# A change to a kernel

A Trainium2 kernel in Tile. Each change is traced through the code before it is run; then its result is given, and at the end why.

## The inputs

From the reference program:

~~~python
D_MODEL = 2048
BATCH = 1
SEQ = 256
DEPTH = 1
GRID_W = 64
CTX_LEN = 256
D_CONV = 2048
CONV_WIDTH = 31
D_RNN = 2048
RNN_BLOCKS = 16
RNN_BW = D_RNN // RNN_BLOCKS
SHORT_CONV = 4
LRU_C = 8.0
EPS = 1e-6
SPLITS = [D_CONV, 2 * D_CONV, 3 * D_CONV, 3 * D_CONV + D_RNN, 3 * D_CONV + 2 * D_RNN,
          3 * D_CONV + 2 * D_RNN + D_MODEL]
D_IN = 3 * D_CONV + 2 * D_RNN + 2 * D_MODEL
RX0 = 3 * D_CONV
RX1 = RX0 + D_RNN
kernel_name = "hybrid_conformer_rglru_dit_block"
_drawn_inputs = setup_inputs
def setup_inputs(seed: int = 0) -> dict:
    key = jax.random.key(seed)
    ks = jax.random.split(key, 24)
    f32 = jnp.float32
    nrm = lambda k, shape, s: jax.random.normal(k, shape, f32) * s
    a0 = jax.random.uniform(ks[20], (DEPTH, 2, D_RNN), f32, 0.9, 0.999)
    s0 = a0 ** (1.0 / LRU_C)
    return {
        "x": nrm(ks[0], (BATCH, SEQ, D_MODEL), 1.0),
        "c": nrm(ks[1], (BATCH, D_MODEL), 1.0),
        "ctx": nrm(ks[2], (BATCH, CTX_LEN, D_MODEL), 1.0),
        "c_ctx": nrm(ks[3], (D_MODEL,), 1.0),
        "w_ada": nrm(ks[4], (DEPTH, D_MODEL, 3 * D_MODEL), 0.5 * D_MODEL ** -0.5),
        "b_ada": nrm(ks[5], (DEPTH, 3 * D_MODEL), 0.01),
        "norm_g": 1.0 + nrm(ks[6], (DEPTH, D_MODEL), 0.05),
        "w_in": nrm(ks[7], (DEPTH, D_MODEL, D_IN), D_MODEL ** -0.5),
        "b_in": nrm(ks[8], (DEPTH, D_IN), 0.01),
        "conv_dw": nrm(ks[9], (DEPTH, CONV_WIDTH, D_CONV), CONV_WIDTH ** -0.5),
        "conv_dw_b": nrm(ks[10], (DEPTH, D_CONV), 0.01),
        "conv_ln_g": 1.0 + nrm(ks[11], (DEPTH, D_CONV), 0.05),
        "conv_ln_b": nrm(ks[12], (DEPTH, D_CONV), 0.01),
        "w_conv_out": nrm(ks[13], (DEPTH, D_CONV, D_MODEL), D_CONV ** -0.5),
        "rnn_conv": nrm(ks[14], (DEPTH, 2, SHORT_CONV, D_RNN), SHORT_CONV ** -0.5),
        "rnn_conv_b": nrm(ks[15], (DEPTH, 2, D_RNN), 0.01),
        "rnn_w_r": nrm(ks[16], (DEPTH, 2, RNN_BLOCKS, RNN_BW, RNN_BW), RNN_BW ** -0.5),
        "rnn_b_r": nrm(ks[17], (DEPTH, 2, D_RNN), 0.01),
        "rnn_w_i": nrm(ks[18], (DEPTH, 2, RNN_BLOCKS, RNN_BW, RNN_BW), RNN_BW ** -0.5),
        "rnn_b_i": nrm(ks[19], (DEPTH, 2, D_RNN), 0.01),
        "rnn_lam": jnp.log(s0) - jnp.log1p(-s0),
        "w_rnn_out": nrm(ks[21], (DEPTH, D_RNN, D_MODEL), D_RNN ** -0.5),
        "w_o": nrm(ks[22], (DEPTH, D_MODEL, D_MODEL), D_MODEL ** -0.5),
        "final_g": 1.0 + nrm(ks[23], (D_MODEL,), 0.05),
    }
def setup_inputs(seed=0):
    import zlib
    import numpy as np
    out = dict(_drawn_inputs(seed))
    spreads = {}
    factors = {'b_ada': 4.516,
     'norm_g': 3.827,
     'b_in': 6.527,
     'conv_dw_b': 8.0,
     'conv_ln_g': 8.0,
     'conv_ln_b': 61.501,
     'rnn_conv_b': 7.09,
     'rnn_b_r': 64.0,
     'rnn_b_i': 51.813}
    for name, (base, spread) in spreads.items():
        noise = np.random.default_rng([zlib.crc32(name.encode()), seed]).standard_normal(out[name].shape)
        drawn = base * np.exp(spread * noise) if base else spread * noise
        out[name] = __import__('jax').numpy.asarray(drawn.astype(out[name].dtype))
    for name, factor in factors.items():
        out[name] = (out[name] * factor).astype(out[name].dtype)
    return out
~~~

## The kernel

This version passes the check below.

~~~python
from collections import deque
from contextlib import ExitStack
import concourse.bass as bass
import concourse.tile as tile
from concourse import mybir
from concourse._compat import with_exitstack
F32 = mybir.dt.float32
F32R = mybir.dt.float32r
AF = mybir.ActivationFunctionType
ALU = mybir.AluOpType
PSUM = bass.MemoryType.PSUM
ADD, MUL, SUB = ALU.add, ALU.mult, ALU.subtract
P = 128
KT = 16
T = 256
GW = 64
CW = 31
NEARLY = 6
XRB = 5
EPS = 1e-6
BUD_XR, BUD_ZR, BUD, BUD_LN = 10.5, 3.0, 3.0, 2.6
BA, BG, BZC, BXR, BZR, BGC, BGR = 0, 16, 32, 48, 64, 80, 96
_PCOLS = {}
_n = 0
for _name, _w in (("b_in", 112), ("b_ada", 96), ("norm_g", 32), ("dw", KT * CW), ("dwb", KT), ("lng", KT),
                  ("lnb", KT), ("rconv", 2 * 4 * KT), ("rcb", 2 * KT), ("br", 2 * KT), ("bi", 2 * KT),
                  ("lam", 2 * KT), ("fg", KT), ("sel", 2), ("cc", 2 * KT)):
    _PCOLS[_name] = (_n, _w)
    _n += _w
NPAR = _n
def block_order():
    seq = [("in", BXR + m) for m in range(NEARLY, KT)]
    seq += [("in", BZR + m) for m in range(KT)]
    seq += [("in", BGR + m) for m in range(KT)]
    for m in range(KT):
        seq += [("in", BA + m), ("in", BG + m)]
    seq += [("rnn", m) for m in range(KT)]
    seq += [("in", BZC + m) for m in range(KT)]
    seq += [("in", BGC + m) for m in range(KT)]
    seq += [("conv", m) for m in range(KT)]
    seq += [("o", m) for m in range(KT)]
    return seq
@with_exitstack
def block_kernel(ctx, tc, xcat, par, wada, wearly, wall, wgate, out):
    nc = tc.nc
    V, A, PE, SP = nc.vector, nc.scalar, nc.tensor, nc.sync
    const = ctx.enter_context(tc.tile_pool(name="const", bufs=1))
    wraw_p = ctx.enter_context(tc.tile_pool(name="wraw", bufs=4))
    whl_p = ctx.enter_context(tc.tile_pool(name="whl", bufs=4))
    ps = ctx.enter_context(tc.tile_pool(name="ps", bufs=6, space=PSUM))
    ps1 = ctx.enter_context(tc.tile_pool(name="ps1", bufs=1, space=PSUM))
    def psum(name):
        return ps.tile([P, 512], F32, tag="b", name=name)
    pt = const.tile([P, NPAR], F32, name="pt")
    SP.dma_start(out=pt, in_=par)
    def pc(name, i, n=1):
        a, w = _PCOLS[name]
        return pt[:, a + i:a + i + n]
    def pall(name):
        a, w = _PCOLS[name]
        return pt[:, a:a + w]
    ones = const.tile([P, P], F32, name="ones")
    V.memset(ones, 1.0 / 2048.0)
    epst = const.tile([P, 1], F32, name="epst")
    V.memset(epst, EPS)
    csil = const.tile([P, KT, 32], F32, name="csil")
    V.memset(csil, 0.0)
    A.activation(out=csil[:, :, 0:2], in_=pall("cc").rearrange("p (k v) -> p k v", v=2), func=AF.Silu)
    sh2 = const.tile([P, KT, 2], F32, name="sh2")
    sc2 = const.tile([P, KT, 2], F32, name="sc2")
    gth = const.tile([P, KT, 2], F32, name="gth")
    hbin = const.tile([P, 112], F32, name="hbin")
    V.tensor_scalar(out=hbin, in0=pall("b_in"), scalar1=0.5, scalar2=None, op0=MUL)
    hdw = pall("dw")
    V.tensor_scalar(out=hdw, in0=hdw, scalar1=0.5, scalar2=None, op0=MUL)
    hbr = const.tile([P, 2 * KT], F32, name="hbr")
    V.tensor_scalar(out=hbr, in0=pall("br"), scalar1=0.5, scalar2=None, op0=MUL)
    hbi = const.tile([P, 2 * KT], F32, name="hbi")
    V.tensor_scalar(out=hbi, in0=pall("bi"), scalar1=0.5, scalar2=None, op0=MUL)
    m4sp = const.tile([P, 2 * KT], F32, name="m4sp")
    p2sp = const.tile([P, 2 * KT], F32, name="p2sp")
    sp_a = const.tile([P, 2 * KT], F32, name="sp_a")
    sp_b = const.tile([P, 2 * KT], F32, name="sp_b")
    sp_c = const.tile([P, 2 * KT], F32, name="sp_c")
    lam = pall("lam")
    A.activation(out=sp_a, in_=lam, func=AF.Abs)
    A.activation(out=sp_a, in_=sp_a, func=AF.Exp, scale=-1.0)
    V.tensor_scalar(out=sp_b, in0=sp_a, scalar1=2.0, scalar2=None, op0=ADD)
    V.reciprocal(out=sp_b, in_=sp_b)
    V.tensor_tensor(out=sp_a, in0=sp_a, in1=sp_b, op=MUL)
    V.tensor_tensor(out=sp_b, in0=sp_a, in1=sp_a, op=MUL)
    V.tensor_scalar(out=sp_c, in0=sp_b, scalar1=1.0 / 17, scalar2=1.0 / 15, op0=MUL, op1=ADD)
    for d in (13, 11, 9, 7, 5, 3, 1):
        V.tensor_tensor(out=sp_c, in0=sp_c, in1=sp_b, op=MUL)
        V.tensor_scalar(out=sp_c, in0=sp_c, scalar1=1.0 / d, scalar2=None, op0=ADD)
    V.tensor_tensor(out=sp_c, in0=sp_c, in1=sp_a, op=MUL)
    V.tensor_scalar(out=sp_a, in0=lam, scalar1=-1.0, scalar2=0.0, op0=MUL, op1=ALU.max)
    V.scalar_tensor_tensor(out=sp_c, in0=sp_c, scalar=2.0, in1=sp_a, op0=MUL, op1=ADD)
    V.tensor_scalar(out=m4sp, in0=sp_c, scalar1=-4.0, scalar2=None, op0=MUL)
    V.tensor_scalar(out=p2sp, in0=sp_c, scalar1=2.0, scalar2=None, op0=MUL)
    xh = const.tile([P, KT, 2, T], F32R, name="xh")
    xl = const.tile([P, KT, 2, T], F32R, name="xl")
    hp = const.tile([P, 2 * KT, T], F32, name="hp")
    hbuf, p2 = hp[:, :KT, :], hp[:, KT:, :]
    xr_ = hp.rearrange("p (k s) t -> p k (s t)", s=2)
    def split(hi, lo, src):
        A.activation(out=hi, in_=src, func=AF.Copy)
        V.tensor_tensor(out=lo, in0=src, in1=hi.bitcast(F32), op=SUB)
    def load(src):
        raw = wraw_p.tile([P, 1024], F32, tag="raw", name="raw")
        SP.dma_start(out=raw, in_=src)
        return raw
    def wsplit(raw):
        hi = whl_p.tile([P, 1024], F32R, tag="whi", name="whi")
        lo = whl_p.tile([P, 1024], F32R, tag="wlo", name="wlo")
        split(hi, lo, raw)
        return hi, lo
    def rsqrt(dst, tmp, src):
        A.activation(out=dst, in_=src, func=AF.Sqrt, bias=epst)
        V.reciprocal(out=dst, in_=dst)
        V.tensor_tensor(out=tmp, in0=dst, in1=dst, op=MUL)
        V.scalar_tensor_tensor(out=tmp, in0=src, scalar=EPS, in1=tmp, op0=ADD, op1=MUL)
        V.tensor_scalar(out=tmp, in0=tmp, scalar1=-0.5, scalar2=1.5, op0=MUL, op1=ADD)
        V.tensor_tensor(out=dst, in0=dst, in1=tmp, op=MUL)
    def ada_mms(acc, raw, rnd):
        for i in range(2):
            k = 2 * rnd + i
            q = k % 4
            PE.matmul(out=acc[32 * q:32 * q + 32, :], lhsT=csil[:, k, :], rhs=raw[:, 512 * i:512 * i + 512],
                      start=(k < 4), stop=(k >= 12), tile_position=(0, 32 * q))
    def ada_fin(acc, row_p, g):
        row = row_p.tile([P, 512], F32, tag="row", name="row")
        V.tensor_copy(row, acc)
        tp = ps1.tile([P, 4, 2], F32, tag="tp", name="tp")
        for i in range(4):
            PE.matmul(out=tp[:, i, :], lhsT=row[:, 128 * i:128 * i + 128], rhs=pall("sel"), start=True, stop=True)
        j, grp = g % 4, g // 4
        dst = (sh2, sc2, gth)[grp][:, 4 * j:4 * j + 4, :]
        V.tensor_tensor(out=dst, in0=tp, in1=pc("b_ada", 8 * g, 8).rearrange("p (k v) -> p k v", v=2), op=ADD)
        if grp == 1:
            V.scalar_tensor_tensor(out=dst, in0=dst, scalar=1.0,
                                   in1=pc("norm_g", 8 * j, 8).rearrange("p (k v) -> p k v", v=2),
                                   op0=ADD, op1=MUL)
        if grp == 2:
            V.tensor_scalar(out=dst, in0=dst, scalar1=0.5, scalar2=None, op0=MUL)
    def mm3(acc, first, last, triples):
        n = len(triples)
        for i, (w, x) in enumerate(triples):
            PE.matmul(out=acc, lhsT=w, rhs=x, start=(first and i == 0), stop=(last and i == n - 1))
    acc0 = [psum(f"xr{m}") for m in range(NEARLY)]
    with ExitStack() as st:
        sp = st.enter_context(tc.tile_pool(name="start", bufs=1))
        ada_p = st.enter_context(tc.tile_pool(name="ada", bufs=8))
        row_p = st.enter_context(tc.tile_pool(name="row", bufs=2))
        def ada_chunk(g):
            acc = ps1.tile([P, 512], F32, tag="ada", name="ada")
            for rnd in range(8):
                raw = ada_p.tile([P, 1024], F32, tag="ada", name="adaraw")
                SP.dma_start(out=raw, in_=wada[g, rnd])
                ada_mms(acc, raw, rnd)
            ada_fin(acc, row_p, g)
        for i in range(4):
            SP.dma_start(out=xr_[:, 4 * i:4 * i + 4, :], in_=xcat[:, 4 * i:4 * i + 4, :])
        ms = ps1.tile([P, 512], F32, tag="tp", name="ms")
        for k in range(KT):
            sq = row_p.tile([P, 512], F32, tag="sq", name="sq")
            A.activation(out=sq, in_=xr_[:, k, :], func=AF.Square)
            PE.matmul(out=ms, lhsT=ones, rhs=sq, start=(k == 0), stop=(k == KT - 1))
        rinv = sp.tile([P, 512], F32, name="rinv")
        rtmp = sp.tile([P, 512], F32, name="rtmp")
        rms = sp.tile([P, 512], F32, name="rms")
        V.tensor_copy(rms, ms)
        rsqrt(rinv, rtmp, rms)
        for j in range(4):
            ada_chunk(j)
            ada_chunk(4 + j)
            wt = [load(wearly[j, i]) for i in range(NEARLY // 2)]
            for k in range(4 * j, 4 * j + 4):
                xk = xr_[:, k, :]
                V.tensor_tensor(out=xk, in0=xk, in1=rinv, op=MUL)
                for s in range(2):
                    V.tensor_scalar(out=xk[:, T * s:T * s + T], in0=xk[:, T * s:T * s + T],
                                    scalar1=sc2[:, k, 1 - s:2 - s], scalar2=sh2[:, k, 1 - s:2 - s],
                                    op0=MUL, op1=ADD)
                split(xh[:, k].rearrange("p s t -> p (s t)"), xl[:, k].rearrange("p s t -> p (s t)"), xk)
            for i in range(NEARLY // 2):
                hi, lo = wsplit(wt[i])
                for b in range(2):
                    m = 2 * i + b
                    tr3 = []
                    for kk in range(4):
                        c = 512 * b + 128 * kk
                        k = 4 * j + kk
                        tr3 += [(hi[:, c:c + 128], xh[:, k]), (hi[:, c:c + 128], xl[:, k])]
                    for kk in range(4):
                        c = 512 * b + 128 * kk
                        tr3 += [(lo[:, c:c + 128], xh[:, 4 * j + kk])]
                    mm3(acc0[m].rearrange("p (s t) -> p s t", s=2), j == 0, j == 3, tr3)
    seq = block_order()
    NS = len(seq)
    raws, parts = {}, {}
    def stage_load(s):
        if s < NS:
            raws[s] = [load(wall[s, h]) for h in range(2)]
    def stage_split(s, h):
        if s < NS:
            parts[s, h] = wsplit(raws[s][h])
    def block_mms(s, acc, movh, movl, half):
        hi, lo = parts.pop((s, half))
        tr3 = []
        for kk in range(8):
            k = 8 * half + kk
            w = hi[:, 128 * kk:128 * kk + 128]
            tr3 += [(w, movh(k)), (w, movl(k))]
        for kk in range(8):
            tr3 += [(lo[:, 128 * kk:128 * kk + 128], movh(8 * half + kk))]
        mm3(acc, half == 0, half == 1, tr3)
    both = (lambda k: xh[:, k], lambda k: xl[:, k])
    lat = (lambda k: xh[:, k, 1, :], lambda k: xl[:, k, 1, :])
    ctxp = (lambda k: xh[:, k, 0, :], lambda k: xl[:, k, 0, :])
    side = deque()
    carry = [0.0]
    def run_side(budget):
        carry[0] += budget
        while side and carry[0] > 0:
            cost, f = side.popleft()
            f()
            carry[0] -= cost
        if not side:
            carry[0] = min(carry[0], 0.0)
    ph1 = ExitStack()
    rp = ph1.enter_context(tc.tile_pool(name="rnn", bufs=2))
    XR, GW_, HU = {}, {}, {}
    emitted = [-1]
    have_h, have_z = set(), set()
    def seg(t, d):
        v = t.rearrange("p (s t) -> p s t", s=2)
        return v if d == 0 else v[:, ::-1, :]
    def tap(d, j, m):
        return pc("rconv", (d * 4 + j) * KT + m)
    def r_evac(m, acc):
        while emitted[0] < 2 * (m - XRB) + 2:
            run_side(0.5)
        xr = XR[m] = rp.tile([P, 2, T], F32, tag="xr", name="xr", bufs=XRB)
        A.activation(out=xr, in_=acc.rearrange("p (s t) -> p s t", s=2), func=AF.Identity,
                     bias=pc("b_in", BXR + m))
        for h in (2 * m, 2 * m + 1):
            r_tick(h)
        if m == KT - 1:
            for h in range(2 * KT, 2 * KT + 5):
                r_tick(h)
    def r_first(h):
        m, d = h // 2, h % 2
        xc = rp.tile([P, 512], F32, tag="xc", name="xc", bufs=5)
        HU[h] = {"xc": xc}
        A.activation(out=seg(xc, d), in_=XR[m], func=AF.Identity, scale=tap(d, 0 if d else 3, m),
                     bias=pc("rcb", d * KT + m))
        if d == 0:
            gw = GW_[m] = rp.tile([P, 512], F32, tag="gw", name="gw", bufs=1)
            SP.dma_start(out=gw, in_=wgate[m])
    def r_tap(h, j):
        m, d = h // 2, h % 2
        xr, xc = XR[m], seg(HU[h]["xc"], d)
        if d == 0:
            o, i, w = xc[:, :, j:], xr[:, :, :T - j], tap(0, 3 - j, m)
        else:
            o, i, w = xc[:, :, :T - j], xr[:, :, j:], tap(1, j, m)
        V.scalar_tensor_tensor(out=o, in0=i, scalar=w, in1=o, op0=MUL, op1=ADD)
    def r_split_hi(h):
        m, d = h // 2, h % 2
        u = HU[h]
        u["ch"] = rp.tile([P, 512], F32R, tag="ch", name="ch", bufs=2)
        u["cl"] = rp.tile([P, 512], F32R, tag="cl", name="cl", bufs=2)
        A.activation(out=u["ch"], in_=u["xc"], func=AF.Copy)
    def r_split_g(m):
        gh = rp.tile([P, 512], F32R, tag="gh", name="gh", bufs=1)
        gl = rp.tile([P, 512], F32R, tag="gl", name="gl", bufs=1)
        split(gh, gl, GW_[m])
        GW_[m] = (gh, gl)
    def r_split_lo(h):
        u = HU[h]
        V.tensor_tensor(out=u["cl"], in0=u["xc"], in1=u["ch"].bitcast(F32), op=SUB)
    def r_gates(h):
        m, d = h // 2, h % 2
        u = HU[h]
        gh, gl = GW_[m]
        ch, cl = u["ch"], u["cl"]
        u["tr"] = rp.tile([P, 512], F32, tag="tr", name="tr", bufs=4)
        u["ti"] = rp.tile([P, 512], F32, tag="ti", name="ti", bufs=3)
        u["a"] = rp.tile([P, 512], F32, tag="a", name="a", bufs=2)
        i = h % 2 * KT + m
        for q, dst, hb in ((0, u["tr"], hbr), (1, u["ti"], hbi)):
            acc = psum("gate")
            c = 128 * (2 * d + q)
            mm3(acc, True, True, [(gh[:, c:c + 128], ch), (gh[:, c:c + 128], cl), (gl[:, c:c + 128], ch)])
            A.activation(out=dst, in_=acc, func=AF.Tanh, scale=0.5, bias=hb[:, i:i + 1])
        A.activation(out=u["a"], in_=u["tr"], func=AF.Exp, scale=m4sp[:, i:i + 1], bias=m4sp[:, i:i + 1])
        A.activation(out=u["tr"], in_=u["tr"], func=AF.Tanh, scale=p2sp[:, i:i + 1], bias=p2sp[:, i:i + 1])
        if d == 1:
            for g in (h - 1, h):
                A.activation(out=HU[g]["tr"], in_=HU[g]["tr"], func=AF.Sqrt)
    def r_mul(h, i):
        u = HU[h]
        if i == 0:
            V.scalar_tensor_tensor(out=u["tr"], in0=u["a"], scalar=1.0, in1=u["tr"], op0=ADD, op1=MUL)
        elif i == 1:
            V.scalar_tensor_tensor(out=u["ti"], in0=u["ti"], scalar=1.0, in1=u["xc"], op0=ADD, op1=MUL)
        else:
            V.tensor_tensor(out=u["ti"], in0=u["ti"], in1=u["tr"], op=MUL)
    def r_scan(h):
        u = HU[h]
        r = (lambda t: t) if h % 2 == 0 else (lambda t: t[:, ::-1])
        V.tensor_tensor_scan(out=r(u["tr"]), data0=r(u["a"]), data1=r(u["ti"]), initial=0.0, op0=MUL, op1=ADD)
    def r_sum(h):
        m = h // 2
        f, b = HU.pop(h - 1)["tr"], HU.pop(h)["tr"]
        del XR[m], GW_[m]
        have_h.add(m)
        if m not in have_z:
            V.tensor_tensor(out=hbuf[:, m], in0=f[:, T:], in1=b[:, :T], op=ADD)
        else:
            hs = rp.tile([P, T], F32, tag="hs", name="hs", bufs=1)
            V.tensor_tensor(out=hs, in0=f[:, T:], in1=b[:, :T], op=ADD)
            hz_product(m, hs)
    def hz_product(m, other):
        V.scalar_tensor_tensor(out=other, in0=other, scalar=0.25, in1=hbuf[:, m], op0=MUL, op1=MUL)
        split(xh[:, m, 0, :], xl[:, m, 0, :], other)
    def r_tick(t):
        s5, s3, s2, s1 = (x if 0 <= x < 2 * KT else None for x in (t - 5, t - 3, t - 2, t - 1))
        def add(x, cost, f, *args):
            if x is not None:
                side.append((cost, lambda: f(x, *args)))
        add(s2, 0.0, r_split_hi)
        add(s5, 0.66, r_mul, 0)
        add(s1, 0.66, r_tap, 1)
        add(s5, 0.66, r_mul, 1)
        add(s1, 0.66, r_tap, 2)
        add(s5, 0.6, r_mul, 2)
        add(s1, 0.66, r_tap, 3)
        add(s5, 0.6, r_scan)
        add(s2, 0.6, r_split_lo)
        if s5 is not None and s5 % 2:
            add(s5, 1.2, r_sum)
        add(s3, 0.0, r_gates)
        if s2 is not None and s2 % 2 == 0:
            side.append((0.6, lambda: r_split_g(s2 // 2)))
        if t < 2 * KT:
            side.append((0.0, lambda: r_first(t)))
        side.append((0.0, lambda: emitted.__setitem__(0, t)))
    def evac_zr(m, acc):
        tz = rp.tile([P, T], F32, tag="tz", name="tz", bufs=2)
        zz = hbuf[:, m] if m not in have_h else rp.tile([P, T], F32, tag="hs", name="zz", bufs=1)
        A.activation(out=tz, in_=acc, func=AF.Tanh, scale=0.5, bias=hbin[:, BZR + m:BZR + m + 1])
        A.activation(out=zz, in_=acc, func=AF.Identity, bias=pc("b_in", BZR + m))
        V.scalar_tensor_tensor(out=zz, in0=tz, scalar=1.0, in1=zz, op0=ADD, op1=MUL)
        have_z.add(m)
        if m in have_h:
            hz_product(m, zz)
    def slot(s, mov, N, budget):
        acc = psum(f"acc{s}")
        view = acc[:, :N] if N == T else acc.rearrange("p (s t) -> p s t", s=2)
        stage_load(s + 2)
        for h in range(2):
            block_mms(s, view, *mov, h)
            stage_split(s + 1, h)
            run_side(budget / 2)
        return acc if N == 512 else acc[:, :N]
    s = 0
    stage_load(0)
    for h in range(2):
        stage_split(0, h)
    stage_load(1)
    for m in range(NEARLY):
        r_evac(m, acc0[m])
    for m in range(NEARLY, KT):
        r_evac(m, slot(s, both, 512, BUD_XR))
        s += 1
    for m in range(KT):
        evac_zr(m, slot(s, lat, T, BUD_ZR))
        s += 1
    for m in range(KT):
        acc = slot(s, lat, T, BUD)
        A.activation(out=p2[:, m], in_=acc, func=AF.Tanh, scale=0.5, bias=hbin[:, BGR + m:BGR + m + 1])
        s += 1
    run_side(1e9)
    ph1.close()
    ph2 = ExitStack()
    cp = ph2.enter_context(tc.tile_pool(name="conv", bufs=1))
    tp2 = ph2.enter_context(tc.tile_pool(name="ctmp", bufs=2))
    vb = hbuf
    cv = cp.tile([P, KT, T], F32, name="cv")
    zc = cp.tile([P, KT, T], F32, name="zc")
    tgc = vb
    av = {}
    def conv_ops(ms):
        ops = []
        def first(m):
            A.activation(out=cv[:, m], in_=vb[:, m], func=AF.Identity,
                         scale=hdw[:, m * CW + 15:m * CW + 16], bias=pc("dwb", m))
        def tapop(m, j):
            d = j - 15
            n = GW - abs(d)
            o0, i0 = max(0, -d), max(0, d)
            o = cv[:, m].rearrange("p (r c) -> p r c", c=GW)[:, :, o0:o0 + n]
            i = vb[:, m].rearrange("p (r c) -> p r c", c=GW)[:, :, i0:i0 + n]
            V.scalar_tensor_tensor(out=o, in0=i, scalar=hdw[:, m * CW + j:m * CW + j + 1], in1=o, op0=MUL, op1=ADD)
        for m in ms:
            ops.append((0.0, lambda m=m: first(m)))
        for j in range(CW):
            if j != 15:
                for m in ms:
                    ops.append((0.37, lambda m=m, j=j: tapop(m, j)))
        return ops
    def evac_a(m, acc):
        av[m] = tp2.tile([P, T], F32, tag="av", name="av")
        A.activation(out=av[m], in_=acc, func=AF.Identity, bias=pc("b_in", BA + m))
    def evac_g(m, acc):
        tg = tp2.tile([P, T], F32, tag="tg", name="tg")
        A.activation(out=tg, in_=acc, func=AF.Tanh, scale=0.5, bias=hbin[:, BG + m:BG + m + 1])
        V.scalar_tensor_tensor(out=vb[:, m], in0=tg, scalar=1.0, in1=av.pop(m), op0=ADD, op1=MUL)
    for m in range(KT):
        evac_a(m, slot(s, lat, T, BUD))
        s += 1
        evac_g(m, slot(s, lat, T, BUD))
        if m % 2:
            side.extend(conv_ops((m - 1, m)))
        s += 1
    for m in range(KT):
        acc = slot(s, ctxp, T, BUD)
        V.scalar_tensor_tensor(out=p2[:, m], in0=p2[:, m], scalar=1.0, in1=acc, op0=ADD, op1=MUL)
        s += 1
    for m in range(KT):
        acc = slot(s, lat, T, BUD)
        A.activation(out=zc[:, m], in_=acc, func=AF.Silu, bias=pc("b_in", BZC + m))
        s += 1
    run_side(1e9)
    rstd = tp2.tile([P, T], F32, tag="rstd", name="rstd", bufs=1)
    mean = tp2.tile([P, T], F32, tag="mean", name="mean", bufs=1)
    var = tp2.tile([P, T], F32, tag="var", name="var", bufs=1)
    mps = ps1.tile([P, T], F32, tag="tp", name="mps")
    for m in range(KT):
        PE.matmul(out=mps, lhsT=ones, rhs=cv[:, m], start=(m == 0), stop=(m == KT - 1))
    V.tensor_copy(mean, mps)
    vps = ps1.tile([P, T], F32, tag="tp", name="vps")
    def ln_center(m):
        V.tensor_tensor(out=cv[:, m], in0=cv[:, m], in1=mean, op=SUB)
        sq = tp2.tile([P, T], F32, tag="sq", name="sq")
        A.activation(out=sq, in_=cv[:, m], func=AF.Square)
        PE.matmul(out=vps, lhsT=ones, rhs=sq, start=(m == 0), stop=(m == KT - 1))
    def ln_rstd():
        V.tensor_copy(var, vps)
        rsqrt(rstd, mean, var)
    def ln_a(m):
        V.tensor_tensor(out=cv[:, m], in0=cv[:, m], in1=rstd, op=MUL)
        A.activation(out=cv[:, m], in_=cv[:, m], func=AF.Silu, scale=pc("lng", m), bias=pc("lnb", m))
    def ln_b(m):
        V.tensor_tensor(out=cv[:, m], in0=cv[:, m], in1=zc[:, m], op=MUL)
        split(xh[:, m, 0, :], xl[:, m, 0, :], cv[:, m])
    for m in range(KT):
        side.append((0.4, lambda m=m: ln_center(m)))
    side.append((5.0, ln_rstd))
    for m in range(KT + 1):
        if m < KT:
            side.append((0.4, lambda m=m: ln_a(m)))
        if m:
            side.append((0.8, lambda m=m: ln_b(m - 1)))
    for m in range(KT):
        acc = slot(s, lat, T, BUD_LN)
        A.activation(out=tgc[:, m], in_=acc, func=AF.Tanh, scale=0.5, bias=hbin[:, BGC + m:BGC + m + 1])
        s += 1
    run_side(1e9)
    def gt_chunk(g):
        acc = ps1.tile([P, 512], F32, tag="ada", name="ada")
        for rnd in range(8):
            ada_mms(acc, load(wada[g, rnd]), rnd)
        ada_fin(acc, tp2, g)
    for m in range(KT):
        acc = slot(s, ctxp, T, 0.0)
        V.scalar_tensor_tensor(out=tgc[:, m], in0=tgc[:, m], scalar=1.0, in1=acc, op0=ADD, op1=MUL)
        V.tensor_tensor(out=p2[:, m], in0=p2[:, m], in1=tgc[:, m], op=ADD)
        split(xh[:, m, 1, :], xl[:, m, 1, :], p2[:, m])
        if m % 4 == 1:
            gt_chunk(8 + m // 4)
        s += 1
    fps = ps1.tile([P, T], F32, tag="tp", name="fps")
    for m in range(KT):
        xt = tp2.tile([P, T], F32, tag="xt", name="xt")
        SP.dma_start(out=xt, in_=xcat[:, m, T:])
        acc = slot(s, lat, T, 0.0)
        V.scalar_tensor_tensor(out=vb[:, m], in0=acc, scalar=gth[:, m, 0:1], in1=xt, op0=MUL, op1=ADD)
        sq = tp2.tile([P, T], F32, tag="sq", name="sq")
        A.activation(out=sq, in_=vb[:, m], func=AF.Square)
        PE.matmul(out=fps, lhsT=ones, rhs=sq, start=(m == 0), stop=(m == KT - 1))
        A.activation(out=vb[:, m], in_=vb[:, m], func=AF.Copy, scale=pc("fg", m))
        s += 1
    V.tensor_copy(var, fps)
    rsqrt(rstd, mean, var)
    for i in range(4):
        o = vb[:, 4 * i:4 * i + 4]
        V.tensor_tensor(out=o, in0=o, in1=rstd.unsqueeze(1).to_broadcast([P, 4, T]), op=MUL)
        SP.dma_start(out=out[:, 4 * i:4 * i + 4, :], in_=o)
    ph2.close()
def _pack(i):
    import numpy as np
    def cols(a):
        a = np.asarray(a)
        return np.moveaxis(a.reshape(a.shape[:-1] + (-1, P)), -1, 0)
    sel = np.zeros((P, 2), np.float32)
    for q in range(4):
        for v in range(2):
            sel[32 * q + v, v] = 1.0
    two = lambda a: np.repeat(cols(a)[:, :, None], 2, axis=2)
    cc = np.stack([cols(i["c"][0]), cols(i["c_ctx"])], axis=2)
    parts = {
        "b_in": cols(i["b_in"][0]), "b_ada": two(i["b_ada"][0]), "norm_g": two(i["norm_g"][0]),
        "dw": np.moveaxis(cols(i["conv_dw"][0]), 1, 2), "dwb": cols(i["conv_dw_b"][0]),
        "lng": cols(i["conv_ln_g"][0]), "lnb": cols(i["conv_ln_b"][0]),
        "rconv": cols(i["rnn_conv"][0]), "rcb": cols(i["rnn_conv_b"][0]), "br": cols(i["rnn_b_r"][0]),
        "bi": cols(i["rnn_b_i"][0]), "lam": cols(i["rnn_lam"][0]), "fg": cols(i["final_g"]),
        "sel": sel, "cc": cc,
    }
    par = np.concatenate([parts[n].reshape(P, -1) for n in _PCOLS], axis=1)
    xcat = np.concatenate([cols(i["ctx"][0]).transpose(0, 2, 1), cols(i["x"][0]).transpose(0, 2, 1)], axis=2)
    wada = i["w_ada"][0].reshape(8, 2, P, 12, 512).transpose(3, 0, 2, 1, 4).reshape(12, 8, P, 1024)
    def tiles(w):
        return w.reshape(KT, P, -1, P).transpose(2, 1, 0, 3)
    mats = {"in": tiles(i["w_in"][0]), "conv": tiles(i["w_conv_out"][0]), "rnn": tiles(i["w_rnn_out"][0]),
            "o": tiles(i["w_o"][0])}
    wall = np.stack([mats[a][m].reshape(P, 2, 1024).transpose(1, 0, 2) for a, m in block_order()])
    e = mats["in"][BXR:BXR + NEARLY].reshape(NEARLY // 2, 2, P, 4, 4 * P)
    wearly = e.transpose(3, 0, 2, 1, 4).reshape(4, NEARLY // 2, P, 1024)
    g = np.stack([i["rnn_w_r"][0], i["rnn_w_i"][0]], axis=1)
    wgate = g.transpose(2, 3, 0, 1, 4).reshape(KT, P, 512)
    return {"xcat": xcat, "par": par, "wada": wada, "wearly": wearly, "wall": wall, "wgate": wgate}
def kernel(**inputs):
    import numpy as _np
    import concourse.bacc as _bacc
    import concourse.tile as _tile
    from concourse import mybir as _mybir
    from concourse.bass_utils import run_bass_kernel_spmd as _run
    nc = _bacc.Bacc("TRN2", target_bir_lowering=False, num_devices=1)
    arrays, args = {}, []
    for name, a in _pack({k: _np.asarray(v) for k, v in inputs.items()}).items():
        a = _np.ascontiguousarray(a)
        arrays[f"in_{name}_dram"] = a
        args.append(nc.dram_tensor(f"in_{name}_dram", a.shape, _mybir.dt.from_np(a.dtype), kind="ExternalInput").ap())
    args.append(nc.dram_tensor("out_0_dram", (P, KT, T), _mybir.dt.float32, kind="ExternalOutput").ap())
    with _tile.TileContext(nc) as tc:
        with tc.manual_schedule():
            block_kernel(tc, *args)
    r = _run(nc, [arrays], core_ids=[0])
    o = r.results[0]["out_0_dram"]
    return _np.ascontiguousarray(o.transpose(2, 1, 0).reshape(1, T, KT * P))
~~~

## The check

Each version is built for the chip and then run in the instruction-level simulator with its race detector on. The run must end, and the outputs must be finite and agree with the reference within bounds. A version can fail by a data race, a semaphore race, a deadlock, NaN or inf, wrong values, a read of memory that it has not written, or a refusal by the build. The simulator fills memory that was never written with NaN and refuses most reads of bytes that still belong to an earlier tile. Tile gives a tile its slot at its first write; tiles of one tag take their slots in the order in which the code first writes them, while other ready work may be reordered; a deadlock over slots is found when the kernel is built. The race detector takes semaphore waits and drains, with what follows from them, as order. Queue order serves between TensorE's matmuls and transposes, except in the row-tile case below; on another engine it does not order a compute instruction's write after an earlier compute instruction's read, whatever the distance. It also counts as data races, when nothing orders them, two engines on one PSUM bank and 32-partition quadrant, reads included; two matmuls from different row tiles of one tiling mode into one bank and quadrant; and two Pool instructions in which different Q7 cores both read or both write the same 16 partitions, the cores being counted from each operand's start partition. A wait on an engine's compute instruction covers its earlier compute instructions. Most reads of SBUF or PSUM bytes last written under another tensor's name are refused, padding included.

## Change 1, to the kernel above

~~~diff
--- before.py
+++ after.py
@@ -129,7 +129,7 @@
             PE.matmul(out=acc[32 * q:32 * q + 32, :], lhsT=csil[:, k, :], rhs=raw[:, 512 * i:512 * i + 512],
                       start=(k < 4), stop=(k >= 12), tile_position=(0, 32 * q))
     def ada_fin(acc, row_p, g):
-        row = row_p.tile([P, 512], F32, tag="row", name="row")
+        row = row_p.tile([P, 512], F32, tag="row", name="row", bufs=1)
         V.tensor_copy(row, acc)
         tp = ps1.tile([P, 4, 2], F32, tag="tp", name="tp")
         for i in range(4):
@@ -152,13 +152,6 @@
         sp = st.enter_context(tc.tile_pool(name="start", bufs=1))
         ada_p = st.enter_context(tc.tile_pool(name="ada", bufs=8))
         row_p = st.enter_context(tc.tile_pool(name="row", bufs=2))
-        def ada_chunk(g):
-            acc = ps1.tile([P, 512], F32, tag="ada", name="ada")
-            for rnd in range(8):
-                raw = ada_p.tile([P, 1024], F32, tag="ada", name="adaraw")
-                SP.dma_start(out=raw, in_=wada[g, rnd])
-                ada_mms(acc, raw, rnd)
-            ada_fin(acc, row_p, g)
         for i in range(4):
             SP.dma_start(out=xr_[:, 4 * i:4 * i + 4, :], in_=xcat[:, 4 * i:4 * i + 4, :])
         ms = ps1.tile([P, 512], F32, tag="tp", name="ms")
@@ -171,10 +164,7 @@
         rms = sp.tile([P, 512], F32, name="rms")
         V.tensor_copy(rms, ms)
         rsqrt(rinv, rtmp, rms)
-        for j in range(4):
-            ada_chunk(j)
-            ada_chunk(4 + j)
-            wt = [load(wearly[j, i]) for i in range(NEARLY // 2)]
+        def early(j, wt):
             for k in range(4 * j, 4 * j + 4):
                 xk = xr_[:, k, :]
                 V.tensor_tensor(out=xk, in0=xk, in1=rinv, op=MUL)
@@ -183,19 +173,36 @@
                                     scalar1=sc2[:, k, 1 - s:2 - s], scalar2=sh2[:, k, 1 - s:2 - s],
                                     op0=MUL, op1=ADD)
                 split(xh[:, k].rearrange("p s t -> p (s t)"), xl[:, k].rearrange("p s t -> p (s t)"), xk)
-            for i in range(NEARLY // 2):
-                hi, lo = wsplit(wt[i])
-                for b in range(2):
-                    m = 2 * i + b
-                    tr3 = []
-                    for kk in range(4):
-                        c = 512 * b + 128 * kk
-                        k = 4 * j + kk
-                        tr3 += [(hi[:, c:c + 128], xh[:, k]), (hi[:, c:c + 128], xl[:, k])]
-                    for kk in range(4):
-                        c = 512 * b + 128 * kk
-                        tr3 += [(lo[:, c:c + 128], xh[:, 4 * j + kk])]
-                    mm3(acc0[m].rearrange("p (s t) -> p s t", s=2), j == 0, j == 3, tr3)
+            w2 = [wsplit(w) for w in wt]
+            def products(m):
+                hi, lo = w2[m // 2]
+                tr3 = []
+                for kk in range(4):
+                    c = 512 * (m % 2) + 128 * kk
+                    k = 4 * j + kk
+                    tr3 += [(hi[:, c:c + 128], xh[:, k]), (hi[:, c:c + 128], xl[:, k])]
+                for kk in range(4):
+                    c = 512 * (m % 2) + 128 * kk
+                    tr3 += [(lo[:, c:c + 128], xh[:, 4 * j + kk])]
+                mm3(acc0[m].rearrange("p (s t) -> p s t", s=2), j == 0, j == 3, tr3)
+            return [lambda m=m: products(m) for m in range(NEARLY)]
+        todo = []
+        for j in range(4):
+            for i, g in enumerate((4 + j, j)):
+                acc = ps1.tile([P, 512], F32, tag="ada", name="ada")
+                for rnd in range(8):
+                    raw = ada_p.tile([P, 1024], F32, tag="ada", name="adaraw")
+                    SP.dma_start(out=raw, in_=wada[g, rnd])
+                    ada_mms(acc, raw, rnd)
+                    if rnd % 3 == 1 and todo:
+                        todo.pop(0)()
+                ada_fin(acc, row_p, g)
+            for f in todo:
+                f()
+            todo = early(j, [load(wearly[j, i]) for i in range(NEARLY // 2)])
+        s = 0
+        for f in todo:
+            f()
     seq = block_order()
     NS = len(seq)
     raws, parts = {}, {}
@@ -356,20 +363,35 @@
         have_z.add(m)
         if m in have_h:
             hz_product(m, zz)
+    gt = {"n": None}
+    def gt_step():
+        n = gt["n"]
+        if n is None or n >= 32:
+            return
+        if n % 8 == 0:
+            gt["acc"] = ps1.tile([P, 512], F32, tag="ada", name="ada")
+        raw = tp2.tile([P, 1024], F32, tag="gtraw", name="gtraw")
+        SP.dma_start(out=raw, in_=wada[8 + n // 8, n % 8])
+        ada_mms(gt["acc"], raw, n % 8)
+        if n % 8 == 7:
+            ada_fin(gt["acc"], tp2, 8 + n // 8)
+        gt["n"] = n + 1
     def slot(s, mov, N, budget):
         acc = psum(f"acc{s}")
         view = acc[:, :N] if N == T else acc.rearrange("p (s t) -> p s t", s=2)
-        stage_load(s + 2)
+        stage_load(s + 3)
         for h in range(2):
             block_mms(s, view, *mov, h)
-            stage_split(s + 1, h)
+            stage_split(s + 2, h)
             run_side(budget / 2)
+        gt_step()
         return acc if N == 512 else acc[:, :N]
     s = 0
-    stage_load(0)
-    for h in range(2):
-        stage_split(0, h)
-    stage_load(1)
+    for i in range(2):
+        stage_load(i)
+        for h in range(2):
+            stage_split(i, h)
+    stage_load(2)
     for m in range(NEARLY):
         r_evac(m, acc0[m])
     for m in range(NEARLY, KT):
@@ -418,6 +440,7 @@
         tg = tp2.tile([P, T], F32, tag="tg", name="tg")
         A.activation(out=tg, in_=acc, func=AF.Tanh, scale=0.5, bias=hbin[:, BG + m:BG + m + 1])
         V.scalar_tensor_tensor(out=vb[:, m], in0=tg, scalar=1.0, in1=av.pop(m), op0=ADD, op1=MUL)
+    gt["n"] = 0
     for m in range(KT):
         evac_a(m, slot(s, lat, T, BUD))
         s += 1
@@ -442,12 +465,19 @@
         PE.matmul(out=mps, lhsT=ones, rhs=cv[:, m], start=(m == 0), stop=(m == KT - 1))
     V.tensor_copy(mean, mps)
     vps = ps1.tile([P, T], F32, tag="tp", name="vps")
+    lsq = {}
     def ln_center(m):
         V.tensor_tensor(out=cv[:, m], in0=cv[:, m], in1=mean, op=SUB)
-        sq = tp2.tile([P, T], F32, tag="sq", name="sq")
+        sq = tp2.tile([P, T], F32, tag="sq", name="sq", bufs=3)
         A.activation(out=sq, in_=cv[:, m], func=AF.Square)
-        PE.matmul(out=vps, lhsT=ones, rhs=sq, start=(m == 0), stop=(m == KT - 1))
+        lsq[m] = sq
+        ln_var(m - 2)
+    def ln_var(m):
+        if m >= 0:
+            PE.matmul(out=vps, lhsT=ones, rhs=lsq.pop(m), start=(m == 0), stop=(m == KT - 1))
     def ln_rstd():
+        ln_var(KT - 2)
+        ln_var(KT - 1)
         V.tensor_copy(var, vps)
         rsqrt(rstd, mean, var)
     def ln_a(m):
@@ -469,18 +499,11 @@
         A.activation(out=tgc[:, m], in_=acc, func=AF.Tanh, scale=0.5, bias=hbin[:, BGC + m:BGC + m + 1])
         s += 1
     run_side(1e9)
-    def gt_chunk(g):
-        acc = ps1.tile([P, 512], F32, tag="ada", name="ada")
-        for rnd in range(8):
-            ada_mms(acc, load(wada[g, rnd]), rnd)
-        ada_fin(acc, tp2, g)
     for m in range(KT):
         acc = slot(s, ctxp, T, 0.0)
         V.scalar_tensor_tensor(out=tgc[:, m], in0=tgc[:, m], scalar=1.0, in1=acc, op0=ADD, op1=MUL)
         V.tensor_tensor(out=p2[:, m], in0=p2[:, m], in1=tgc[:, m], op=ADD)
         split(xh[:, m, 1, :], xl[:, m, 1, :], p2[:, m])
-        if m % 4 == 1:
-            gt_chunk(8 + m // 4)
         s += 1
     fps = ps1.tile([P, T], F32, tag="tp", name="fps")
     for m in range(KT):
@@ -488,11 +511,14 @@
         SP.dma_start(out=xt, in_=xcat[:, m, T:])
         acc = slot(s, lat, T, 0.0)
         V.scalar_tensor_tensor(out=vb[:, m], in0=acc, scalar=gth[:, m, 0:1], in1=xt, op0=MUL, op1=ADD)
-        sq = tp2.tile([P, T], F32, tag="sq", name="sq")
+        sq = tp2.tile([P, T], F32, tag="sq", name="sq", bufs=3)
         A.activation(out=sq, in_=vb[:, m], func=AF.Square)
-        PE.matmul(out=fps, lhsT=ones, rhs=sq, start=(m == 0), stop=(m == KT - 1))
+        if m:
+            PE.matmul(out=fps, lhsT=ones, rhs=sqp, start=(m == 1), stop=False)
+        sqp = sq
         A.activation(out=vb[:, m], in_=vb[:, m], func=AF.Copy, scale=pc("fg", m))
         s += 1
+    PE.matmul(out=fps, lhsT=ones, rhs=sqp, start=False, stop=True)
     V.tensor_copy(var, fps)
     rsqrt(rstd, mean, var)
     for i in range(4):
~~~

### Trace

1. The diff, hunk by hunk.
   - `ada_fin`: tag `row` goes to `bufs=1`.
   - Start phase: `ada_chunk` goes. `early(j, wt)` normalises, splits, and returns six delayed `products`, which are popped among the next j's `ada_mms`. The chunk order becomes 4+j, then j. Tags: `ada`, `raw`, `whi`, `wlo`, `acc0` banks.
   - `gt_step` in `slot`: tag `gtraw` in `tp2`, PSUM tag `ada`, and `row`/`tp` through `ada_fin`.
   - `slot` lookahead: load s+3, split s+2. The prologue splits 0 and 1 and loads 2.
   - `gt["n"] = 0` before the a/g loop; `gt_chunk` goes.
   - `ln_center`: `sq` gets `bufs=3` and its matmul is delayed by two. The last loop: matmul delayed by one, through `sqp`.

2. `row` with one slot. `V.tensor_copy(row, acc)` of chunk g+1 waits for the four `PE.matmul(... lhsT=row ...)` of chunk g. Those precede every matmul of g+1 on TensorE, and nothing in them needs the new row. No cycle.

3. Early data order. `early(j, ...)` reads `sc2` and `sh2` at k = 4j..4j+3. Chunk g = 4+j has grp 1 and j%4 = j, so it writes `sc2[:, 4j:4j+4]`; g = j writes `sh2`. Both `ada_fin` calls stand before `todo = early(...)`. The order of the two chunks does not matter, since they write different tiles.

4. Delayed products. At j=0 `todo` is empty. At j=1, `rnd % 3 == 1` is true at 1, 4, 7: three pops per chunk, six over two chunks, equal to NEARLY. The final set runs after the loop, still inside the `with`. Does a closure catch the wrong j or weights? `products` sits inside `early`, so `j` and `w2` belong to that call, and `m=m` binds m. `start` is set at j==0, i==0 for each m, and `stop` at j==3. Each `acc0[m]` is a bank of its own, so one group's start cannot clear another's bits: the Trainium skill's PSUM page gives the cleared region as one 2 KiB bank by the quadrants written.

5. Interleaving with `ada_mms`. The `ada` accumulator is in `ps1`; products write `ps` banks. PSUM use is 6 + `tp` + `ada` = 8 banks. All of these contract over 128 partitions, and `tile_position=(0, 32 * q)` varies only the column tile. No two row tiles meet.

6. Weight slots in the early phase. `w2` holds three `whi`/`wlo` of four. At j=1, does `wsplit` come before the old three are finished? The six pops exhaust `todo` before `early(1, ...)` is called, so all readers of the old tiles already stand in the code. Raw tiles: three loads, then three splits, on four slots.
   The cross-engine waits are also acyclic: products(j-1) wait for ACT/DVE splits written earlier than the chunk's `tensor_copy`, and the `ada` raw DMAs wait only for earlier `ada_mms`.

7. Main lookahead. Prologue: raws 0 (two), split; raws 1, split; raws 2 left pending. Four `whi` are live: (0,0), (0,1), (1,0), (1,1).
   Slot 0: `stage_load(3)` brings pending raws to four, of slots freed by splits of 0 and 1. `block_mms(0, h=0)` pops (0,0), then `stage_split(2, 0)` takes that slot; the same for h=1.
   Middle, s=40: `stage_load(43)` with raws 42 pending makes four, using the slots of 41, which were split in slot 39. Splits (42,h) take the slots of (40,h), whose matmuls are already written.
   Tail: at s = NS-3 the load of NS is skipped; the splits stop at s+2 = NS. Slot NS-1 pops parts made in slot NS-3. Counts fit exactly, and no tile's last reader comes after the request for its slot.

8. `gt_step`. In the first phase `n` is None and it returns. The a/g loop calls `slot` 32 times, giving n = 0..31: n=0 opens `acc`, n=7 ends g=8, n=31 ends g=11. Is the group well formed? `ada_mms` at rnd 0 and 1 covers k=0..3 with start, one for each quadrant, and k=12..15 with stop at rnd 6, 7. Between slots other matmuls use other banks. `gtraw` has two slots; the third DMA waits for the matmuls of n-2, already written. `tp2` is assigned before any call reaches it. `gth` is first read in the last loop, `scalar=gth[:, m, 0:1]`, after g=8..11 have written all 16 columns and applied the 0.5.
   `tp` in `ps1` is then free: `mps` is first written after `run_side(1e9)` and after the `ada_fin` of n=31.

9. Space, in bytes per partition. Const: `pt` has 1090 columns, padded 4384; `ones` 512, `epst` 32, `csil` 2048, three modulators 384, `hbin` 448, seven small tiles 896, `hp`/`xh`/`xl` 98304: 107008. `wraw` 16384 and `whl` 32768: 156160.
   Phase 2: `cv`+`zc` 32768; `av`, `tg` 4096; three statistics 3072; `sq` 3072; `xt` 2048; `row` 2048; `gtraw` 8192. Total 211456, under about 212,800 by about 1,400 only.
   Does this margin hold? The unchanged first-phase pool `rnn` is 10240+10240+2048+8192+4096+8192+6144+4096+1024+2048 = 56320, giving 212480 on the same base, and that already builds. The new peak is 1024 lower. The start phase is 201216.

10. Layer norm delay. `ln_center(m)` allocates sq m while m-1 and m-2 are live; m-3 was popped by `ln_var` in `ln_center(m-1)`. Three slots suffice. m=0 and 1 issue no matmul; m=2 issues 0 with start; m=15 issues 13; `ln_rstd` issues 14 and 15, stop on 15, then reads `vps`. All sixteen terms are there before the copy.

11. Final delay. m=1 issues sq0 with `start=(m == 1)`; m=15 issues sq14; the trailing line issues sq15 with stop, before `V.tensor_copy(var, fps)`. At most two `sq` are live of three. `fps` takes the `tp` bank after `vps` was copied out.

12. New operands: `gtraw` is a full [P, 1024] SBUF tile written by one DMA and read whole by matmuls, the same form as `adaraw`. Slices, dtypes and partitions of moved instructions are unchanged.

13. Weighing: no fault was found. The riskiest access is the split two blocks ahead into four `whl` slots; it is closed by `block_mms(s, view, *mov, h)` standing before `stage_split(s + 2, h)`. The narrow SBUF total is bounded by the larger peak of the first phase. The forecast is that the version passes.

Verdict before the run: it passes the check (chance of passing: 92 in 100).

### Result

The version passed the check.

## Why change 1 passed

A near version deadlocked:

~~~text
DeadlockException: Deadlock detected!
Tile whi_4830 (needed by I-4832, InstActivation from kernel.py::107) is waiting for a slot of tag 'whi' (without tag= or offset=, a tile's tag is its name) of pool 'whl' (bufs=4); all of that tag's slots are held by whi_4692, whi_4720, whi_4754, whi_4782.
Tile raw_4802 (needed by I-4803, InstDMACopy from kernel.py::111) is waiting for a slot of tag 'raw' (without tag= or offset=, a tile's tag is its name) of pool 'wraw' (bufs=4); all of that tag's slots are held by raw_4726, raw_4728, raw_4797, raw_4799.
If the tiles on a line above must be live at the same time, raise bufs= for their tag or give some of them another tag.
[cut]
~~~

From that version to this one:

~~~diff
--- before.py
+++ after.py
@@ -130,5 +130,5 @@
                       start=(k < 4), stop=(k >= 12), tile_position=(0, 32 * q))
     def ada_fin(acc, row_p, g):
-        row = row_p.tile([P, 512], F32, tag="row", name="row")
+        row = row_p.tile([P, 512], F32, tag="row", name="row", bufs=1)
         V.tensor_copy(row, acc)
         tp = ps1.tile([P, 4, 2], F32, tag="tp", name="tp")
@@ -371,5 +371,7 @@
         if n % 8 == 0:
             gt["acc"] = ps1.tile([P, 512], F32, tag="ada", name="ada")
-        ada_mms(gt["acc"], load(wada[8 + n // 8, n % 8]), n % 8)
+        raw = tp2.tile([P, 1024], F32, tag="gtraw", name="gtraw")
+        SP.dma_start(out=raw, in_=wada[8 + n // 8, n % 8])
+        ada_mms(gt["acc"], raw, n % 8)
         if n % 8 == 7:
             ada_fin(gt["acc"], tp2, 8 + n // 8)
@@ -379,9 +381,9 @@
         view = acc[:, :N] if N == T else acc.rearrange("p (s t) -> p s t", s=2)
         stage_load(s + 3)
-        gt_step()
         for h in range(2):
             block_mms(s, view, *mov, h)
             stage_split(s + 2, h)
             run_side(budget / 2)
+        gt_step()
         return acc if N == 512 else acc[:, :N]
     s = 0
~~~

The place closest to breaking is the weight staging in `slot`. After `stage_load(s + 3)` all four `raw` slots are taken by blocks s+2 and s+3, and all four `whi` slots by blocks s and s+1. The message fits this: four `raw` and four `whi` holders, and two waiters in the part printed.

In the near version `gt_step()` stood next and called `load(wada[...])`, a fifth `raw` (likely raw_4802). A `raw` slot frees only when `stage_split(s + 2, h)` has read it; that split needs a `whi` slot (likely whi_4830), freed by `block_mms(s, ...)`. Those matmuls stand on TensorE behind the `ada_mms` that reads the fifth `raw`. The cycle closes, and the build stops it.

Here `tag="gtraw"` in `tp2` takes that tile off the full tag, and `gt_step()` follows both halves, when the splits of s+2 stand in the code and only s+3 holds `raw`. By the code each of these two edits alone breaks the cycle; neither was run alone. The third edit, `bufs=1` for `row`, touches neither tag; it saves 2048 bytes in `tp2`, without which `gtraw` would bring phase 2 to 213504 bytes, over the limit of about 212,800.

The rule comes from code and message: where `tc.manual_schedule()` keeps each engine in its written order, as here, an instruction must not need, directly or through the tile it reads, a slot whose release depends on instructions behind it on its own queue.

On a chip. No chip run of this version is shown, and a pass in the simulator leaves that open.

The trace in hindsight. Steps 7 and 8 decided it: step 7 counts four `raw` and four `whi` tiles, exactly full, and step 8 gives the gate weights two `gtraw` slots of their own. Step 7's count shows why a further `raw` read ahead of the two halves would fail, but never says so.

Step 6 is incomplete in one clause: "the `ada` raw DMAs wait only for earlier `ada_mms`". They are also issued on SP behind the `load(wearly[j, i])` DMAs, whose `raw` slots wait for earlier splits, and those for earlier products. All stand earlier, so no cycle arises.

Recounted: 211456 bytes (margin about 1,400) and 212480 bytes (margin about 350), 32 calls of `gt_step` that do work (every `slot` calls it, and the others return at once), six pops. The pass settles the narrow space total; the separate effect of the two edits is not run.

To carry over. When a prefetch distance grows until a tag's slots are exactly full, check every other user of that tag: where `tc.manual_schedule()` keeps the written order, a further tile must not be read on a queue ahead of the instructions that lead to a slot's release.
